# A change to a kernel

A Trainium2 kernel in raw Bass. Each change is traced through the code before it is run; then its result is given, and at the end why.

## The inputs

From the reference program:

~~~python
D_MODEL = 1024
BATCH = 1
SEQ = 128
DEPTH = 1
DEC_BATCH = 1
DEC_SEQ = 1024
PAST_LEN = 128
GRID_W = 64
D_MIX = D_MODEL
D_POOL = D_MIX // 2
D_LRU = D_MIX - D_POOL
D_IN = D_POOL + 2 * D_LRU
POOL_WINDOWS = (2, 4, 8, 16)
N_POOL_GROUPS = len(POOL_WINDOWS)
POOL_GROUP_W = D_POOL // N_POOL_GROUPS
N_LRU_HEADS = 8
LRU_HEAD_DIM = D_LRU // N_LRU_HEADS
CONV_W = 4
CONV_LEFT = CONV_W // 2
LRU_C = 8.0
N_EXPERTS = 16
EC_FACTOR = 2
D_EXPERT = 1024
N_MOD = 6
EPS = 1e-6
kernel_name = "hybrid_pool_rglru_ec_diffusion_step"
_drawn_inputs = setup_inputs
def setup_inputs(seed: int = 0) -> dict:
    key = jax.random.key(seed)
    ks = jax.random.split(key, 32)
    f32 = jnp.float32
    nrm = lambda k, shape, s: jax.random.normal(k, shape, f32) * s
    u = jax.random.uniform(ks[20], (DEPTH, 2, D_LRU), f32, 0.9, 0.999)
    sig = u ** (1.0 / LRU_C)
    lam = jnp.log(sig) - jnp.log1p(-sig)
    return {
        'x_prompt': nrm(ks[0], (BATCH, SEQ, D_MODEL), 1.0),
        'x_sample': nrm(ks[1], (DEC_BATCH, DEC_SEQ, D_MODEL), 1.0),
        'state_rglru': nrm(ks[2], (DEC_BATCH, DEPTH, 2, D_LRU), 0.5),
        'c': nrm(ks[3], (DEC_BATCH, D_MODEL), 1.0),
        'c_ctx': nrm(ks[4], (D_MODEL,), 1.0),
        'w_mod': nrm(ks[5], (DEPTH, D_MODEL, N_MOD * D_MODEL), 0.5 * D_MODEL ** -0.5),
        'b_mod': nrm(ks[6], (DEPTH, N_MOD * D_MODEL), 0.01),
        'g_norm_mix': 1.0 + nrm(ks[7], (DEPTH, D_MODEL), 0.02),
        'g_norm_ffn': 1.0 + nrm(ks[8], (DEPTH, D_MODEL), 0.02),
        'w_in': nrm(ks[9], (DEPTH, D_MODEL, D_IN), D_MODEL ** -0.5),
        'w_pool': nrm(ks[10], (DEPTH, N_POOL_GROUPS, POOL_GROUP_W, POOL_GROUP_W), POOL_GROUP_W ** -0.5),
        'pool_scale': 0.5 + nrm(ks[11], (DEPTH, D_POOL), 0.1),
        'w_conv': nrm(ks[12], (DEPTH, CONV_W, D_LRU), CONV_W ** -0.5),
        'b_conv': nrm(ks[13], (DEPTH, D_LRU), 0.01),
        'w_gate_a': nrm(ks[14], (DEPTH, 2, N_LRU_HEADS, LRU_HEAD_DIM, LRU_HEAD_DIM), LRU_HEAD_DIM ** -0.5),
        'b_gate_a': nrm(ks[15], (DEPTH, 2, N_LRU_HEADS, LRU_HEAD_DIM), 0.01),
        'w_gate_x': nrm(ks[16], (DEPTH, 2, N_LRU_HEADS, LRU_HEAD_DIM, LRU_HEAD_DIM), LRU_HEAD_DIM ** -0.5),
        'b_gate_x': nrm(ks[17], (DEPTH, 2, N_LRU_HEADS, LRU_HEAD_DIM), 0.01),
        'lru_lambda': lam,
        'w_out': nrm(ks[18], (DEPTH, D_MIX, D_MODEL), D_MIX ** -0.5),
        'w_router': nrm(ks[19], (DEPTH, D_MODEL, N_EXPERTS), D_MODEL ** -0.5),
        'w_exp_gate': nrm(ks[21], (DEPTH, N_EXPERTS, D_MODEL, D_EXPERT), D_MODEL ** -0.5),
        'w_exp_up': nrm(ks[22], (DEPTH, N_EXPERTS, D_MODEL, D_EXPERT), D_MODEL ** -0.5),
        'w_exp_down': nrm(ks[23], (DEPTH, N_EXPERTS, D_EXPERT, D_MODEL), D_EXPERT ** -0.5),
        'g_final': 1.0 + nrm(ks[24], (D_MODEL,), 0.02),
    }
def setup_inputs(seed=0):
    import zlib
    import numpy as np
    out = dict(_drawn_inputs(seed))
    spreads = {}
    factors = {'state_rglru': 2.879,
     'g_norm_mix': 5.114,
     'g_norm_ffn': 8.0,
     'pool_scale': 2.851,
     'b_gate_a': 8.0,
     'b_gate_x': 8.0,
     'g_final': 2.857}
    for name, (base, spread) in spreads.items():
        noise = np.random.default_rng([zlib.crc32(name.encode()), seed]).standard_normal(out[name].shape)
        drawn = base * np.exp(spread * noise) if base else spread * noise
        out[name] = __import__('jax').numpy.asarray(drawn.astype(out[name].dtype))
    for name, factor in factors.items():
        out[name] = (out[name] * factor).astype(out[name].dtype)
    return out
~~~

## The kernel

This version passes the check below. Parts that the changes do not touch are left out, as marked.

~~~python
from contextlib import ExitStack
import numpy as np
import concourse.bass as bass
from concourse import mybir
D = 1024
P = 128
KC = D // P
N_LAT, N_CTX = 1024, 128
T = N_LAT + N_CTX
NT = T // P
CTX_TILE = NT - 1
SEG = T // 3
GRID_W, GRID_H = 64, N_LAT // 64
PAD = 8
PW = GRID_W + 2 * PAD
PH = GRID_H + 2 * PAD
NG = 4
LC = 4
CONV_W = 4
NE, CAP_L, CAP_C = 16, 128, 16
CAP = CAP_L + CAP_C
EPS = 1e-6
UW = 256
UN = KC * UW
RAW = 6
TILES_A = 4
SPLIT = 4
UPE = 12
ROWS = {}
# ... lines 30 to 35 left out
SHIFT1, SCALE1, GATE1, SHIFT2, SCALE2, GATE2 = (8 * i for i in range(6))
NMOD1, NMOD2 = 8, 16
def hybrid_step_kernel(nc, x_prompt, x_sample, state_rglru, c, c_ctx, w_mod, b_mod, g_norm_mix, g_norm_ffn,
# ... lines 39 to 42 left out
    ACT = mybir.ActivationFunctionType
    ALU = mybir.AluOpType
    AX = mybir.AxisListType
# ... lines 46 to 53 left out
    JOB = {j: n for n, j in enumerate(j for j in order if j[0] != "M")}
    NJOBS = len(JOB)
    POOL_ORDER = (3, 2, 1, 0)
    IN_CHUNK = {"P": 0, "L": 4, "E": 8}
# ... lines 58 to 61 left out
        elif j[0] in IN_CHUNK:
# ... lines 63 to 66 left out
    UNIT = {u: n for n, u in enumerate(units)}
    OUT0 = UNIT[("out", 0)]
    MOE0 = len(units)
    def slot(n):
        return n % RAW
    def loads(n):
        return 16 * (n // RAW + 1)
    h_rows = nc.dram_tensor("h_rows", [T, D], f32).ap()
    y_rows = nc.dram_tensor("y_rows", [T, D], f32).ap()
    ctx = ExitStack()
    phase1, phase2, moe = ExitStack(), ExitStack(), ExitStack()
    def sb(name, shape, dt=f32, stack=ctx):
        return stack.enter_context(nc.sbuf_tensor(name, shape, dt))
    def sem(name):
        return ctx.enter_context(nc.semaphore(name))
    with ctx:
        ps = ctx.enter_context(nc.psum_tensor("ps", [P, 8, 512], f32))
# ... lines 84 to 93 left out
        mod = sb("mod", [P, 48, 2])
        scale_a = sb("scale_a", [P, KC, 2])
# ... lines 96 to 122 left out
        h_t = sb("h_t", [P, KC, T], stack=phase1)
# ... lines 124 to 135 left out
        UL, UC = 2, N_LAT + 5
# ... lines 137 to 145 left out
        NI = GRID_W + GRID_H + N_CTX
# ... lines 147 to 177 left out
        hid = sb("hid", [P, KC, 2, CAP], f32r, stack=moe)
        down, down_c = sb("down", [P, KC, CAP_L], stack=moe), sb("down_c", [P, KC, CAP_C], stack=moe)
        o_l = sb("o_l", [CAP_L, D], stack=moe)
        o_c = sb("o_c", [CAP_C, D], stack=moe)
        o_part = sb("o_part", [P, P], stack=moe)
        junk2 = sb("junk2", [P, D], stack=moe)
        g_fin = sb("g_fin", [P, D], stack=moe)
        moe.close()
        loaded = [sem(f"unit_loaded_{i}") for i in range(RAW)]
        rows_loaded, ident_loaded = sem("rows_loaded"), sem("ident_loaded")
        x_loaded = [sem(f"x_loaded_{t}") for t in range(NT)]
        small_loaded = sem("small_loaded")
        res_loaded = [sem(f"res_loaded_{i}") for i in range(2)]
        ones_ready = sem("ones_ready")
        vecs_turned, vecs_ready, silu_ready = sem("vecs_turned"), sem("vecs_ready"), sem("silu_ready")
        mods_done, mod1_ready, mod2_ready = sem("mods_done"), sem("mod1_ready"), sem("mod2_ready")
        mod_rows_ready, mod1_turned, part_ready = sem("mod_rows_ready"), sem("mod1_turned"), sem("part_ready")
        half_ready, sq_ready, rstd_ready, xn_ready = sem("half_ready"), sem("sq_ready"), sem("rstd_ready"), sem("xn_ready")
        job_done, job_read = sem("job_done"), sem("job_read")
        lam_act, lam_dve, rate_ready = sem("lam_act"), sem("lam_dve"), sem("rate_ready")
        pads_ready, up_ready, conv_done = sem("pads_ready"), sem("up_ready"), sem("conv_done")
        decay_ready, scan_done, gelu_used = sem("decay_ready"), sem("scan_done"), sem("gelu_used")
        box_ready, pooled = sem("box_ready"), sem("pooled")
        diag_ready, rows_spread, rows_kept = sem("diag_ready"), sem("rows_spread"), sem("rows_kept")
        state_turned, state_kept, state_stored = sem("state_turned"), sem("state_kept"), sem("state_stored")
        act_step, dve_step, pool_step = sem("act_step"), sem("dve_step"), sem("pool_step")
        w_out_hi, w_out_lo, y_out_hi, y_out_lo = (sem("w_out_hi"), sem("w_out_lo"), sem("y_out_hi"), sem("y_out_lo"))
        mix_done, mix_read, x1_ready = sem("mix_done"), sem("mix_read"), sem("x1_ready")
        sq2_ready, rstd2_ready, xn2_ready, hn2_ready = sem("sq2_ready"), sem("rstd2_ready"), sem("xn2_ready"), sem("hn2_ready")
        h_stored = [sem(f"h_stored_{i}") for i in range(2)]
        y_stored = [sem(f"y_stored_{i}") for i in range(2)]
        hn2_turned, hn2_t_ready, logits_done = sem("hn2_turned"), sem("hn2_t_ready"), sem("logits_done")
        max_ready, exp_ready, probs_ready = sem("max_ready"), sem("exp_ready"), sem("probs_ready")
        probs_turned, aff_ready = sem("probs_turned"), sem("aff_ready")
        top_ready, top_turned, routed = sem("top_ready"), sem("top_turned"), sem("routed")
        gi_ready, gathered, x_turned, xt_hi, xt_lo = (sem("gather_index_ready"), sem("gathered"), sem("x_turned"),
                                                      sem("xt_hi"), sem("xt_lo"))
# ... lines 215 to 228 left out
        SMALL = 16 * 12
        END_STEP = 8
        def tile(s):
            return slice(TILES[s] * P, (TILES[s] + 1) * P)
        LAG = 3
        def vec(name):
            a, b = ROWS[name]
            return vecs[:, a:b]
        def stream(t):
            return 1 if t == CTX_TILE else 0
        def unit_source(kind, u):
            w = {"mod": w_mod, "in": w_in, "out": w_out}[kind]
            return w[0, :, u * UW:(u + 1) * UW].rearrange("(k p) n -> p k n", p=P)
        def x_tile(t):
            return x_prompt[0, :, :] if t == CTX_TILE else x_sample[0, t * P:(t + 1) * P, :]
        def y_end(t):
            a = t % 2 * (KC // 2)
            return raw[:, slot(MOE0 + (UPE - RAW) + t // 2), a:a + KC // 2, :].rearrange("p k n -> p (k n)")
        def out_tile(t):
            return y_prompt[0, :, :] if t == CTX_TILE else y_sample[0, t * P:(t + 1) * P, :]
        TILES = list(range(NT - 1)) + [CTX_TILE]
# ... lines 250 to 254 left out
        EARLY_ROWS = ("c", "c_ctx", "g_mix", "g_ffn", "pool_scale")
        block = ctx.enter_context(nc.Block())
        @block.sync
        def _(sp):
            def wait_used(n):
                kind, u = units[n]
                if kind == "mod" and u < NMOD1:
                    sp.wait_ge(mods_done, u + 1)
                elif kind == "mod":
                    sp.wait_ge(part_ready, u - NMOD1 + 1)
                else:
                    sp.wait_ge(job_done, 1 + max(JOB[(x, k)] for x, a in IN_CHUNK.items() for k in range(4)
                                                 if (a + k) // 2 == u))
            def load_unit(n):
                kind, u = units[n]
                if n >= RAW:
                    wait_used(n - RAW)
                sp.dma_start(raw[:, slot(n), :, :], unit_source(kind, u)).then_inc(loaded[slot(n)], 16)
            for name, (a, b) in ROWS.items():
                if name not in EARLY_ROWS:
# ... lines 275 to 277 left out
            def load_residual(s):
                if s >= 2:
                    sp.wait_ge(x1_ready, s - 1)
                else:
                    sp.wait_ge(scan_done, 2 * LC)
                    sp.wait_ge(job_read, NJOBS)
                    sp.wait_ge(gelu_used, LC)
                    sp.wait_ge(pooled, NG)
                sp.dma_start(x_res[:, s % 2, :], x_tile(TILES[s])).then_inc(res_loaded[s % 2], 16)
            EXPERTS = {"g": w_exp_gate, "u": w_exp_up, "d": w_exp_down}
            def load_expert(e, j):
                kind, k = ("gu"[j % 2], j // 2) if j < 8 else ("d", j - 8)
                first = not isinstance(e, int)
                w = EXPERTS[kind]
                src = w[0, bass.ds(e, 1), :, k * UW:(k + 1) * UW] if first else w[0, e:e + 1, :, k * UW:(k + 1) * UW]
                sp.dma_start(raw[:, slot(MOE0 + j), :, :], src.rearrange("o (k p) n -> p (o k) n", p=P))\
                  .then_inc(loaded[slot(MOE0 + j)], 16)
# ... lines 295 to 301 left out
                load_expert(0, j)
            with sp.Fori(1, NE) as e:
                for j in range(UPE):
                    sp.wait_ge(lo_done, e * UPE + (j - RAW + 1))
                    load_expert(e, j)
            sp.dma_start(g_fin[:, :], g_final.partition_broadcast(P)).then_inc(g_fin_loaded, 16)
            sp.wait_ge(scattered, 32 * (NE - 1))
            for t in range(NT + 4):
                if t < NT:
                    if t % 2 == 0:
                        sp.wait_ge(lo_done, (NE - 1) * UPE + (UPE - RAW) + t // 2 + 1)
                    sp.dma_start(y_end(t), y_rows[t * P:(t + 1) * P, :]).then_inc(y_loaded[t], 16)
                if t >= 4:
                    sp.wait_ge(end_ready, t - 3)
                    sp.dma_start(out_tile(t - 4), y_end(t - 4)).then_inc(stored, 16)
            sp.wait_ge(stored, 16 * NT)
            sp.wait_ge(last_stored, 32)
            sp.wait_ge(state_stored, 16)
        @block.scalar
        def _(act):
            steps = [0]
            def link(ins):
                ins.then_inc(act_step, 1)
                steps[0] += 1
                act.wait_ge(act_step, steps[0])
            act.dma_start(ident[:, :], identity).then_inc(ident_loaded, 16)
            for name in EARLY_ROWS:
                a, b = ROWS[name]
                act.dma_start(rows_in[a:b, :], sources[name].rearrange("(r n) -> r n", n=P)).then_inc(rows_loaded, 16)
            act.dma_start(rows_st[:, :], state_rglru[0, 0].rearrange("r (k n) -> (r k) n", n=P)).then_inc(rows_loaded, 16)
            for t in range(NT):
                act.dma_start(x_in[:, t, :], x_tile(t)).then_inc(x_loaded[t], 16)
            act.wait_ge(vecs_ready, 2)
            a = ROWS["c"][0]
            act.activation(silu_c[:, :, :], vecs[:, a:a + 16].rearrange("p (s k) -> p k s", s=2), ACT.Silu)\
               .then_inc(silu_ready, 1)
            for t in range(NT):
# ... lines 339 to 343 left out
            act.wait_ge(lam_dve, 1)
            act.activation(lam_t[:, 3, :], lam_t[:, 2, :], ACT.Ln).then_inc(lam_act, 1)
            def bank_parts(j, dst):
                for n in range(3):
                    yield ps[:, 3 * (j % 2) + n, 0:SEG], dst[:, n * SEG:(n + 1) * SEG]
            def out_weight_high(u):
                if u == 0:
                    act.wait_ge(scan_done, 2 * LC)
                    act.wait_ge(pooled, NG)
                act.wait_ge(loaded[slot(OUT0 + u)], loads(OUT0 + u))
                act.activation(w_hi[:, u, :, :], raw[:, slot(OUT0 + u), :, :], ACT.Copy).then_inc(w_out_hi, 1)
            for job in order:
                if job[0] == "M":
                    continue
                j = JOB[job]
                kind, k = job[0], job[1]
                if job == ("E", LC - 1):
                    out_weight_high(0)
                if kind == "x":
                    if k == 0:
                        act.wait_ge(mod1_ready, 1)
                    act.wait_ge(job_done, j + 1)
                    for n, (a, b, s) in enumerate(((0, 512, 0), (512, N_LAT, 0), (N_LAT, T, 1))):
                        last_i = act.activation(h_t[:, k, a:b], ps[:, 3 * (j % 2) + n, 0:b - a], ACT.Identity,
                                                scale=scale_a[:, k, s:s + 1], bias=mod[:, SHIFT1 + k, s:s + 1])
                    last_i.then_inc(job_read, 1)
                elif kind == "L":
                    if k == 0:
                        act.wait_ge(up_ready, 1)
                    else:
                        act.wait_ge(conv_done, k)
                    act.wait_ge(job_done, j + 1)
                    b = 3 * (j % 2)
                    act.activation(up[:, UL:UL + SEG], ps[:, b, 0:SEG], ACT.Copy)
                    act.activation(up[:, UL + SEG:UL + 2 * SEG], ps[:, b + 1, 0:SEG], ACT.Copy)
                    act.activation(up[:, UL + 2 * SEG:UL + N_LAT], ps[:, b + 2, 0:N_LAT - 2 * SEG], ACT.Copy)
                    act.activation(up[:, UC:UC + N_CTX], ps[:, b + 2, N_LAT - 2 * SEG:SEG], ACT.Copy).then_inc(job_read, 1)
                elif kind == "P":
                    q = POOL_ORDER.index(k)
                    act.wait_ge(pads_ready, 1)
                    if q >= 2:
                        act.wait_ge(pooled, q - 1)
                    act.wait_ge(job_done, j + 1)
                    for n in range(3):
                        rows = (SEG if n < 2 else N_LAT - 2 * SEG) // GRID_W
                        at = n * SEG // GRID_W
                        act.activation(pad_l[:, q % 2, at:at + rows, PAD:PAD + GRID_W],
                                       ps[:, 3 * (j % 2) + n, 0:rows * GRID_W].rearrange("p (r w) -> p r w", w=GRID_W),
                                       ACT.Copy)
                    act.activation(pad_c[:, q % 2, PAD:PAD + N_CTX], ps[:, 3 * (j % 2) + 2, N_LAT - 2 * SEG:SEG],
                                   ACT.Copy).then_inc(job_read, 1)
                elif kind == "E":
                    if k > 0:
                        act.wait_ge(gelu_used, k)
                    else:
                        act.wait_ge(conv_done, LC)
                    act.wait_ge(job_done, j + 1)
                    for src, dst in bank_parts(j, gelu):
                        last_i = act.activation(dst, src, ACT.Gelu_apprx_tanh)
                    last_i.then_inc(job_read, 1)
                elif kind == "G":
                    _, k, r, ax = job
                    d = 2 * k + r
                    m = r * LC + k
                    if ax == 0:
                        if d > 0:
                            act.wait_ge(scan_done, d)
                        act.wait_ge(job_done, j + 1)
                        for src, dst in bank_parts(j, r_a):
                            last_i = act.activation(dst, src, ACT.Sigmoid, bias=vec("b_gate_a")[:, m:m + 1])
                        last_i.then_inc(job_read, 1)
                    else:
                        act.wait_ge(job_done, j + 1)
                        for src, dst in bank_parts(j, i_b):
                            last_i = act.activation(dst, src, ACT.Sigmoid, bias=vec("b_gate_x")[:, m:m + 1])
                        last_i.then_inc(job_read, 1)
                        act.wait_ge(rate_ready, 1)
                        act.wait_ge(job_read, JOB[("G", k, r, 0)] + 1)
                        link(act.activation(tau[:, :], r_a[:, :], ACT.Tanh, scale=rate[:, 0, m:m + 1]))
                        act.activation(r_a[:, :], r_a[:, :], ACT.Exp, scale=rate[:, 1, m:m + 1])
                        act.activation(tau[:, :], tau[:, :], ACT.Sqrt).then_inc(decay_ready, 1)
                elif kind == "O":
                    act.wait_ge(job_done, j + 1)
                    for src, dst in bank_parts(j, y_t[:, k, :]):
                        last_i = act.activation(dst, src, ACT.Copy, scale=vec("pool_scale")[:, k:k + 1])
                    last_i.then_inc(job_read, 1)
            def mixer_high(s):
                if s >= 2:
                    act.wait_ge(mix_done, s - 1)
                act.activation(y_hi[:, s % 2, :, 0:P], y_t[:, :, tile(s)], ACT.Copy).then_inc(y_out_hi, 1)
            for q in range(16):
# ... lines 435 to 440 left out
                if q == 7:
                    act.wait_ge(gelu_used, LC)
                    act.wait_ge(job_read, NJOBS)
                    act.wait_ge(part_ready, NMOD2)
                    mixer_high(0)
            mixer_high(1)
            for s in range(NT + 1):
# ... lines 448 to 459 left out
                if s < NT:
# ... lines 461 to 468 left out
                    for h in range(2):
                        last_i = act.activation(hn2_t[:, s % 2, 4 * h:4 * h + 4, :],
                                                ps[:, 4 + h, :].rearrange("p (k n) -> p k n", k=4), ACT.Copy)
                    last_i.then_inc(hn2_t_ready, 1)
            def split_high(e, j):
                m = e * UPE + j
                load_base = e * (16 * UPE // RAW)
                act.wait_ge(loaded[slot(MOE0 + j)], load_base + loads(MOE0 + j))
                if not (isinstance(e, int) and e == 0 and j < SPLIT):
                    act.wait_ge(unit_done, m + (1 - SPLIT))
                act.activation(split[:, j % SPLIT, 0, :, :], raw[:, slot(MOE0 + j), :, :], ACT.Copy).then_inc(hi_done, 1)
            def hidden_high(e, k):
                act.wait_ge(mul_done, e * 4 + (k + 1))
                if not (isinstance(e, int) and e == 0):
                    act.wait_ge(unit_done, e * UPE)
                act.activation(hid[:, 2 * k:2 * k + 2, 0, :], hid_f[:, k % 2, :, :], ACT.Copy).then_inc(hid_hi, 1)
            def after_product(e, j):
                if j < 8 and j % 2 == 0:
                    k = j // 2
                    act.wait_ge(psum_read, e * UPE + (j + 1))
                    if not (isinstance(e, int) and e == 0 and k < 2):
                        act.wait_ge(mul_done, e * 4 + (k - 1))
                    act.activation(gate_s[:, k % 2, :, :], gate_f[:, k % 2, :, :], ACT.Silu).then_inc(silu_done, 1)
                    if k > 0:
                        hidden_high(e, k - 1)
                elif j == 7:
                    hidden_high(e, 3)
            def input_high(e):
                act.wait_ge(x_turned, e + 1)
                act.activation(xt[:, :, 0, CAP_L:CAP], ps[:, 0, 0:KC * CAP_C].rearrange("p (k n) -> p k n", k=KC),
                               ACT.Copy).then_inc(xt_c_hi, 1)
                for h in range(2):
                    last_i = act.activation(xt[:, 4 * h:4 * h + 4, 0, 0:CAP_L],
                                            ps[:, 6 + h, :].rearrange("p (k n) -> p k n", k=4), ACT.Copy)
                last_i.then_inc(xt_hi, 1)
            def expert(e, is_first, is_last):
                for j in range(UPE):
                    if not (is_first and j < LAG):
                        split_high(e, j)
                    if j >= LAG:
                        after_product(e, j - LAG)
                    if j == 7 + LAG and not is_last:
                        input_high(e + 1)
                    if is_last and j >= END_STEP:
                        last_norm(j - END_STEP)
            def last_norm(t):
                act.wait_ge(y_loaded[t], 16)
                if t > 0:
                    act.wait_ge(sq3_ready, t)
                act.activation(junk2[:, :], y_end(t), ACT.Square, accum_out=sumsq[:, 2, t:t + 1]).then_inc(sq3_ready, 1)
# ... lines 519 to 536 left out
        def _(pool):
            steps = [0]
            def link(ins):
                ins.then_inc(pool_step, 1)
                steps[0] += 1
                pool.wait_ge(pool_step, steps[0])
# ... lines 543 to 545 left out
            def root(norm, t, ready, done, n=P):
                pool.wait_ge(ready, t + 1)
                x = rstd[0:n, norm, t:t + 1]
                link(pool.tensor_scalar(x, sumsq[0:n, norm, t:t + 1], 1.0 / D, EPS, ALU.mult, ALU.add))
                pool.tensor_tensor(x, x, half[0:n, :], ALU.pow).then_inc(done, 1)
            for t in range(NT):
                root(0, t, sq_ready, rstd_ready)
            pool.wait_ge(job_done, KC)
            pool.memset(w_gates[:, :, :, :, :], 0.0).then_inc(pool_step, 1)
            pool.memset(pad_l[:, :, :, :], 0.0).then_inc(pool_step, 1)
# ... lines 556 to 568 left out
            pool.dma_start(w_r[:, :, :], w_router[0].rearrange("(k p) e -> p k e", p=P)).then_inc(small_loaded, 16)
            pool.nop().then_inc(pads_ready, 1)
            def doubling(g, first, middle, final, take, size):
                spans, a, b = [], 0, size
                for s in range(g, -1, -1):
                    spans.insert(0, (a, b))
                    h = max(1, 2 ** (s - 1))
                    a, b = a - h, b + h
                src = first
                for s, (a, b) in enumerate(spans):
                    left, right = (1, 0) if s == 0 else (2 ** (s - 1), 2 ** (s - 1))
                    dst = final if s == g else take(middle[s % 2], a, b)
                    link(pool.tensor_tensor(dst, take(src, a - left, b - left), take(src, a + right, b + right), ALU.add))
                    src = middle[s % 2]
            def along_row(buf, a, b):
                return buf[:, :, PAD + a:PAD + b]
            def along_column(buf, a, b):
                return buf[:, PAD + a:PAD + b, :]
            def along_line(buf, a, b):
                return buf[:, PAD + a:PAD + b]
            wide = [b[:, 0:GRID_H * PW].rearrange("p (r w) -> p r w", w=PW) for b in box]
            high = [b[:, :].rearrange("p (r w) -> p r w", w=GRID_W) for b in box]
            for q, g in enumerate(POOL_ORDER):
                if q > 0:
                    pool.wait_ge(pooled, q)
                pool.wait_ge(job_read, JOB[("P", g)] + 1)
                doubling(g, pad_c[:, q % 2, :], box_c, along_line(box_c[g % 2], 0, N_CTX), along_line, N_CTX)
                doubling(g, pad_l[:, q % 2, :, :], wide, tall[:, PAD:PAD + GRID_H, :], along_row, GRID_W)
                doubling(g, tall, high, along_column(high[g % 2], 0, GRID_H), along_column, GRID_H)
                pool.nop().then_inc(box_ready, 1)
            pool.wait_ge(state_kept, 1)
            pool.dma_start(new_state[0, 0].rearrange("r (k n) -> (r k) n", n=P), st_rows[:, :])\
# ... lines 601 to 613 left out
            def pause(before):
                if not (isinstance(before, int) and before == 0):
                    pool.wait_ge(paused, before)
                pool.tensor_tensor(spare[:, 1:2], spare[:, 0:1], spare[:, 0:1], ALU.add).then_inc(paused, 1)
            def gather(e, paused_before):
                if not (isinstance(e, int) and e == 0):
                    pool.wait_ge(x_turned, e)
                pool.wait_ge(gi_ready, e + 1)
                pause(paused_before)
                pool.indirect_dma_start(x_l[:, :], None, h_rows, bass.IndirectOffsetOnAxis(ap=gi_lat[:, :], axis=0))\
                    .then_inc(gathered, 16)
                pool.indirect_dma_start(x_c[:, :], None, h_rows, bass.IndirectOffsetOnAxis(ap=gi_ctx[:, :], axis=0))\
                    .then_inc(gathered, 16)
            def scatter(e, paused_before):
                pool.wait_ge(out_scaled, e + 1)
                pause(paused_before)
                pool.indirect_dma_start(y_rows, bass.IndirectOffsetOnAxis(ap=si_lat[:, :], axis=0), o_l[:, :], None,
                                        compute_op=ALU.add).then_inc(scattered, 16)
                pool.indirect_dma_start(y_rows.rearrange("t (k n) -> (t k) n", n=P),
                                        bass.IndirectOffsetOnAxis(ap=si_ctx[:, :], axis=0), o_part[:, :], None,
                                        compute_op=ALU.add).then_inc(scattered, 16)
                pool.wait_ge(scattered, e * 32 + 32)
            gather(0, 0)
# ... lines 637 to 661 left out
        def _(dve):
            steps = [0]
            def link(ins):
                ins.then_inc(dve_step, 1)
                steps[0] += 1
                dve.wait_ge(dve_step, steps[0])
# ... lines 668 to 675 left out
            dve.wait_ge(lam_act, 1)
            dve.tensor_scalar(lam_t[:, 2, :], lam_t[:, 1, :], 1.0, None, ALU.add).then_inc(lam_dve, 1)
            dve.wait_ge(lam_dve, 1)
            link(dve.tensor_scalar(lam_t[:, 4, :], lam_t[:, 2, :], -1.0, None, ALU.add))
# ... lines 680 to 685 left out
            link(dve.tensor_tensor(lam_t[:, 3, :], lam_t[:, 3, :], lam_t[:, 1, :], ALU.mult))
            link(dve.tensor_scalar(lam_t[:, 0, :], vec("lam"), -1.0, 0.0, ALU.mult, ALU.max))
            link(dve.tensor_tensor(lam_t[:, 0, :], lam_t[:, 0, :], lam_t[:, 3, :], ALU.add))
            link(dve.tensor_scalar(rate[:, 0, :], lam_t[:, 0, :], 4.0, None, ALU.mult))
            dve.tensor_scalar(rate[:, 1, :], lam_t[:, 0, :], -8.0, None, ALU.mult).then_inc(rate_ready, 1)
            def add_bias(a, b):
                v = vecs[:, a:b].unsqueeze(2).broadcast_to([P, b - a, 2])
                link(dve.tensor_tensor(mod[:, a:b, :], ps[:, 6, 2 * a:2 * b].rearrange("p (k s) -> p k s", s=2), v, ALU.add))
            def one_plus_scale(a, g):
                return dve.scalar_tensor_tensor(out=scale_a[:, :, :], in0=mod[:, a:a + KC, :], scalar=1.0,
                                                in1=vec(g).unsqueeze(2).broadcast_to([P, KC, 2]),
                                                op0=ALU.add, op1=ALU.mult)
            for u in range(0, NMOD1, 2):
                dve.wait_ge(mods_done, u + 2)
                dve.tensor_copy(mod_rows[:, u * UW:(u + 2) * UW], ps[0:2, u // 2, :]).then_inc(mod_rows_ready, 1)
            dve.wait_ge(mod1_turned, 1)
            add_bias(0, 2 * NMOD1)
            one_plus_scale(SCALE1, "g_mix").then_inc(mod1_ready, 1)
            SEQS = ((UL, 0, N_LAT), (UC, N_LAT, N_CTX))
            def conv(k):
                w0 = ROWS["w_conv"][0]
                dve.wait_ge(job_read, JOB[("L", k)] + 1)
                if k >= 2:
                    dve.wait_ge(job_done, JOB[("G", k - 2, 1, 1)] + 1)
                for o, a, n in SEQS:
                    u = up[:, o - 2:o - 2 + n]
                    link(dve.tensor_scalar(xc[:, k % 2, a:a + n], u, vecs[:, w0 + k:w0 + k + 1],
                                           vec("b_conv")[:, k:k + 1], ALU.mult, ALU.add))
                for tap in range(1, CONV_W):
                    for i, (o, a, n) in enumerate(SEQS):
                        u = up[:, o - 2 + tap:o - 2 + tap + n]
                        ins = dve.scalar_tensor_tensor(out=xc[:, k % 2, a:a + n], in0=u,
                                                       scalar=vecs[:, w0 + LC * tap + k:w0 + LC * tap + k + 1],
                                                       in1=xc[:, k % 2, a:a + n], op0=ALU.mult, op1=ALU.add)
                        if tap == CONV_W - 1 and i == 1:
                            ins.then_inc(conv_done, 1)
                        elif i == 1:
                            link(ins)
            def scan(k, r):
# ... lines 725 to 733 left out
                    def run(x):
                        x = x[:, a:b]
                        return x if r == 0 else x[:, ::-1]
# ... lines 737 to 740 left out
                if r == 1:
                    dve.tensor_tensor(y_t[:, LC + k, :], y_t[:, LC + k, :], tau[:, :], ALU.add).then_inc(scan_done, 1)
                    dve.wait_ge(scan_done, d + 1)
                else:
                    dve.nop().then_inc(scan_done, 1)
            def pooling(g):
                q = POOL_ORDER.index(g)
# ... lines 748 to 759 left out
            def gated(k):
                dve.wait_ge(job_read, JOB[("E", k)] + 1)
                dve.tensor_tensor(y_t[:, LC + k, :], y_t[:, LC + k, :], gelu[:, 0:T], ALU.mult).then_inc(gelu_used, 1)
            def modulate(u):
# ... lines 764 to 782 left out
            def out_weight_low(u):
                dve.wait_ge(w_out_hi, u + 1)
                dve.tensor_tensor(w_lo[:, u, :, :], raw[:, slot(OUT0 + u), :, :], w_hi[:, u, :, :].bitcast(f32),
                                  ALU.subtract).then_inc(w_out_lo, 1)
            modulate(0)
            modulate(1)
            dve.wait_ge(job_done, KC)
            link(dve.memset(up[:, 0:UL], 0.0))
            link(dve.memset(up[:, UL + N_LAT:UC], 0.0))
# ... lines 792 to 829 left out
            def mixer_low(s):
                dve.wait_ge(y_out_hi, s + 1)
                dve.tensor_tensor(y_lo[:, :, tile(s)], y_t[:, :, tile(s)], y_hi[:, s % 2, :, 0:P].bitcast(f32), ALU.subtract)\
                   .then_inc(y_out_lo, 1)
            dve.wait_ge(mods_done, NMOD1 + NMOD2)
            add_bias(2 * NMOD1, 48)
            link(one_plus_scale(SCALE2, "g_ffn"))
            dve.nop().then_inc(mod2_ready, 1)
            dve.wait_ge(pooled, NG)
            for q in range(16):
# ... lines 840 to 856 left out
            def top_round(aff, work, best, index, n, rounds):
                src = aff if n == 0 else work[(n - 1) % 2]
                link(dve.max(best[:, 8 * n:8 * n + 8], src))
                ins = dve.max_index(index[:, 8 * n:8 * n + 8], best[:, 8 * n:8 * n + 8], src)
                if n < rounds - 1:
                    link(dve.match_replace(work[n % 2], best[:, 8 * n:8 * n + 8], src, -1.0))
                else:
                    link(ins)
            ROUNDS = CAP_L // 8
            done = [0]
            def rounds(n):
                for m in range(done[0], min(done[0] + n, 2 * ROUNDS)):
                    if m < ROUNDS:
                        top_round(aff_a[:, :], [w[:, 0:TILES_A * P] for w in aff_w], top_a, top_ai, m, ROUNDS)
                    else:
                        top_round(aff_b[:, :], [w[:, 0:N_LAT - TILES_A * P] for w in aff_w], top_b, top_bi, m - ROUNDS, ROUNDS)
                    done[0] += 1
            def softmax_max(t):
                dve.wait_ge(logits_done, t + 1)
                dve.tensor_reduce(logit_max[:, t:t + 1], ps[:, 6, 0:NE], AX.X, ALU.max, negate=True).then_inc(max_ready, 1)
            def softmax_rows(t):
                dve.wait_ge(exp_ready, t + 1)
                link(dve.reciprocal(prob_inv[:, t:t + 1], prob_sum[:, t:t + 1]))
                dve.tensor_scalar(probs[:, t, :], probs[:, t, :], prob_inv[:, t:t + 1], None, ALU.mult)\
                   .then_inc(probs_ready, 1)
            def affinities(t):
                dve.wait_ge(probs_turned, t + 1)
                a = TILES[t] * P
                dst = (aff_c[:, :] if TILES[t] == CTX_TILE else aff_a[:, a:a + P] if TILES[t] < TILES_A else
                       aff_b[:, a - TILES_A * P:a - TILES_A * P + P])
                dve.tensor_copy(dst, ps[0:NE, 7, 0:P]).then_inc(aff_ready, 1)
                dve.wait_ge(aff_ready, t + 1)
            for s in range(NT + 1):
                if s < NT:
# ... lines 891 to 899 left out
                    dve.wait_ge(mix_read, s + 1)
                    dve.tensor_tensor(x1[:, s % 2, :], x1[:, s % 2, :], x_res[:, s % 2, :], ALU.add).then_inc(x1_ready, 1)
                if s >= 1:
                    softmax_max(s - 1)
# ... lines 904 to 923 left out
            link(dve.tensor_copy(rev_bf[:, :], top_bi[:, ::-1]))
            dve.tensor_scalar(rev_bf[:, :], rev_bf[:, :], float(TILES_A * P), None, ALU.add).then_inc(top_ready, 1)
            link(dve.tensor_copy(top_cf[:, :], top_ci[:, :]))
            dve.tensor_scalar(top_cf[:, :], top_cf[:, :], float(N_LAT), None, ALU.add).then_inc(top_ready, 1)
            dve.wait_ge(top_turned, 6)
            link(dve.tensor_copy(pair[:, :, :], ps[:, 4, 0:4 * NE].rearrange("p (n e) -> p n e", n=4)))
            dve.tensor_tensor(g_lat[:, :], pair[:, 0, :], pair[:, 2, :], ALU.max).then_inc(routed, 1)
            dve.tensor_tensor(pair_d[:, 0, :], pair[:, 0, :], pair[:, 2, :], ALU.is_ge).then_inc(dve_step, 1)
            dve.tensor_tensor(pair_d[:, 1, :], pair[:, 1, :], pair[:, 3, :], ALU.subtract).then_inc(dve_step, 1)
# ... lines 933 to 944 left out
            dve.tensor_copy(g2_cols[:, :].rearrange("p (k n) -> p k n", n=CAP_C),
                            mod[:, GATE2:GATE2 + KC, 1].unsqueeze(2).broadcast_to([P, KC, CAP_C])).then_inc(rows_copied, 1)
            dve.wait_ge(routed, 5)
            def column(x, e):
                return x[:, e:e + 1] if isinstance(e, int) else x[:, bass.ds(e, 1)]
            def gather_index(e):
                dve.wait_ge(routed, 5)
                dve.tensor_copy(gi_lat[:, :], column(i_lat, e))
                dve.tensor_copy(gi_ctx[:, :], column(i_ctx, e)).then_inc(gi_ready, 1)
            def split_low(e, j):
                dve.wait_ge(hi_done, e * UPE + (j + 1))
                dve.tensor_tensor(split[:, j % SPLIT, 1, :, :], raw[:, slot(MOE0 + j), :, :],
                                  split[:, j % SPLIT, 0, :, :].bitcast(f32), ALU.subtract).then_inc(lo_done, 1)
            def hidden_low(e, k):
                dve.wait_ge(hid_hi, e * 4 + (k + 1))
                dve.tensor_tensor(hid[:, 2 * k:2 * k + 2, 1, :], hid_f[:, k % 2, :, :],
                                  hid[:, 2 * k:2 * k + 2, 0, :].bitcast(f32), ALU.subtract).then_inc(hid_lo, 1)
# ... lines 962 to 984 left out
            def input_c_low(e):
                dve.wait_ge(xt_c_hi, e + 1)
                dve.tensor_tensor(xt[:, :, 1, CAP_L:CAP], ps[:, 0, 0:KC * CAP_C].rearrange("p (k n) -> p k n", k=KC),
                                  xt[:, :, 0, CAP_L:CAP].bitcast(f32), ALU.subtract).then_inc(xt_c_lo, 1)
            def input_low(e):
                dve.wait_ge(xt_hi, e + 1)
                for h in range(2):
                    ins = dve.tensor_tensor(xt[:, 4 * h:4 * h + 4, 1, 0:CAP_L],
                                            ps[:, 6 + h, :].rearrange("p (k n) -> p k n", k=4),
                                            xt[:, 4 * h:4 * h + 4, 0, 0:CAP_L].bitcast(f32), ALU.subtract)
                ins.then_inc(xt_lo, 1)
            def scatter_index(e):
                dve.wait_ge(routed, 8)
                dve.tensor_copy(si_lat[:, :], column(i_lat, e))
                dve.tensor_copy(si_ctx[:, :], column(i_part, e))
                dve.tensor_copy(sg_lat[:, :], column(g_lat, e))
                dve.tensor_copy(sg_ctx[:, :], column(g_part, e)).then_inc(si_ready, 1)
# ... lines 1002 to 1040 left out
            def last_norm(t):
                dve.wait_ge(g_fin_loaded, 16)
                dve.wait_ge(rstd3_ready, t + 1)
                dve.scalar_tensor_tensor(out=y_end(t), in0=y_end(t), scalar=rstd[:, 2, t:t + 1], in1=g_fin[:, :],
                                         op0=ALU.mult, op1=ALU.mult).then_inc(end_ready, 1)
# ... lines 1046 to 1067 left out
            dve.wait_ge(out_scaled, NE)
            dve.tensor_tensor(x_l[:, :], x_l[:, :], o_l[:, :], ALU.add).then_inc(sum_ready, 1)
            dve.tensor_tensor(x_c[:, :], x_c[:, :], o_c[:, :], ALU.add).then_inc(sum_ready, 1)
            dve.wait_ge(sum_ready, 2)
            dve.wait_ge(rstd4_ready, 1)
# ... lines 1073 to 1078 left out
        def _(pe):
# ... lines 1080 to 1095 left out
            def modulate(u):
                pe.wait_ge(part_ready, u + 1)
                for i in range(2):
                    for s in range(2):
                        col = 2 * (2 * (NMOD1 + u) + i) + s
                        ins = pe.matmul(ps[:, 6, col:col + 1], part[:, u % 2, s, i * P:(i + 1) * P], ones[:, 0:1],
                                        start=True, stop=True)
                ins.then_inc(mods_done, 1)
            for job in order:
                if job[0] == "M":
                    if job[1] == 1:
                        pe.wait_ge(mod1_ready, 1)
                        pe.wait_ge(ones_ready, 1)
                    if job[1] > 0:
                        modulate(job[1] - 1)
                    continue
                j = JOB[job]
                b = 3 * (j % 2)
                if j >= 2:
                    pe.wait_ge(job_read, j - 1)
                kind, k = job[0], job[1]
                if kind == "x":
                    if k == 0:
                        pe.wait_ge(xn_ready, NT)
                    for t in range(NT):
                        ins = pe.transpose(ps[:, b + t // 4, (t % 4) * P:(t % 4 + 1) * P], x_in[:, t, k * P:(k + 1) * P],
                                           ident[:, :])
                    ins.then_inc(job_done, 1)
                elif kind in IN_CHUNK:
                    ch = IN_CHUNK[kind] + k
                    n = UNIT[("in", ch // 2)]
                    if job == ("L", 0):
                        pe.wait_ge(job_read, KC)
                    pe.wait_ge(loaded[slot(n)], loads(n))
                    for kk in range(KC):
                        for seg in range(3):
                            ins = pe.matmul(ps[:, b + seg, 0:SEG], raw[:, slot(n), kk, (ch % 2) * P:(ch % 2 + 1) * P],
                                            h_t[:, kk, seg * SEG:(seg + 1) * SEG], start=(kk == 0), stop=(kk == KC - 1))
                    ins.then_inc(job_done, 1)
                elif kind == "G":
                    _, k, r, ax = job
                    pe.wait_ge(small_loaded, SMALL)
                    pe.wait_ge(conv_done, k + 1)
                    for seg in range(3):
                        ins = pe.matmul(ps[:, b + seg, 0:SEG], w_gates[:, ax, r, k, :],
                                        xc[:, k % 2, seg * SEG:(seg + 1) * SEG], start=True, stop=True)
                    ins.then_inc(job_done, 1)
                else:
                    pe.wait_ge(pooled, POOL_ORDER.index(k) + 1)
                    for seg in range(3):
                        ins = pe.matmul(ps[:, b + seg, 0:SEG], w_p[:, k, :], y_t[:, k, seg * SEG:(seg + 1) * SEG],
                                        start=True, stop=True)
                    ins.then_inc(job_done, 1)
            modulate(NMOD2 - 1)
            pe.wait_ge(scan_done, 2 * LC)
# ... lines 1151 to 1154 left out
            for q in range(16):
# ... lines 1156 to 1158 left out
                pe.matmul(ps[:, 6 + q % 2, :], ones[:, :], box[q % 2][:, PH * GRID_W - 512:], start=True, stop=True)\
                  .then_inc(rows_spread, 1)
            pe.wait_ge(job_read, NJOBS)
            pe.wait_ge(gelu_used, LC)
            pe.wait_ge(rows_kept, 16)
            def out_product(s, half, chunks):
                for k in chunks:
                    hi, lo = y_hi[:, s % 2, k, 0:P], y_lo[:, k, tile(s)]
                    for n, (y, w) in enumerate(((hi, w_hi), (hi, w_lo), (lo, w_hi))):
                        ins = pe.matmul(ps[:, 2 * (s % 2) + half, :].rearrange("p (u n) -> p u n", u=2), y,
                                        w[:, 2 * half:2 * half + 2, k, :],
                                        start=(k == 0 and n == 0), stop=(k == KC - 1 and n == 2))
                if half == 1 and chunks[-1] == KC - 1:
                    ins.then_inc(mix_done, 1)
# ... lines 1173 to 1218 left out
            def turn_input(e):
                pe.wait_ge(gathered, e * 32 + 32)
                if not (isinstance(e, int) and e == 0):
                    pe.wait_ge(psum_read, e * UPE - 5)
                    if not (isinstance(e, int) and e == 1):
                        pe.wait_ge(out_scaled, e - 1)
                for k in range(KC):
                    pe.transpose(ps[:, 6 + k // 4, (k % 4) * P:(k % 4 + 1) * P], x_l[:, k * P:(k + 1) * P], ident[:, :])
                for k in range(KC):
                    ins = pe.transpose(ps[:, 0, k * CAP_C:(k + 1) * CAP_C], x_c[:, k * P:(k + 1) * P],
                                       ident[0:CAP_C, 0:CAP_C])
                ins.then_inc(x_turned, 1)
# ... lines 1231 to 1269 left out
            def expert(e, is_first, is_last):
                for j in range(UPE):
                    product(e, j, is_last)
                    if j == 0 and not is_first:
                        turn_rows(e - 1)
                    if j == 7 and not is_last:
                        turn_input(e + 1)
# ... lines 1277 to 1283 left out
_INS = ["x_prompt", "x_sample", "state_rglru", "c", "c_ctx", "w_mod", "b_mod", "g_norm_mix", "g_norm_ffn", "w_in",
        "w_pool", "pool_scale", "w_conv", "b_conv", "w_gate_a", "b_gate_a", "w_gate_x", "b_gate_x", "lru_lambda",
        "w_out", "w_router", "w_exp_gate", "w_exp_up", "w_exp_down", "g_final"]
_OUTS = [((1, N_CTX, D), "float32"), ((1, N_LAT, D), "float32"), ((1, 1, 2, LC * P), "float32")]
def window_counts():
    out = np.zeros((NG, GRID_W + GRID_H + N_CTX), np.float32)
    for g in range(NG):
        w, at = 2 ** (g + 1), 0
        for n in (GRID_W, GRID_H, N_CTX):
            t = np.arange(n)
            count = np.minimum(t + w - w // 2, n) - np.maximum(t - w // 2, 0)
            out[g, at:at + n] = 1.0 / count
            at += n
    return out
def kernel(**inputs):
# ... lines 1299 to 1305 left out
    for name in _INS + list(consts):
        a = np.ascontiguousarray(inputs[name] if name in inputs else consts[name])
        arrays[f"in_{name}_dram"] = a
        args.append(nc.dram_tensor(f"in_{name}_dram", a.shape, _mybir.dt.from_np(a.dtype), kind="ExternalInput").ap())
    for i, (shape, dtype) in enumerate(_OUTS):
        args.append(nc.dram_tensor(f"out_{i}_dram", shape, _mybir.dt.from_np(np.dtype(dtype)),
# ... lines 1312 to 1316 left out
~~~

## The check

Each version is built for the chip and then run in the instruction-level simulator with its race detector on. The run must end, and the outputs must be finite and agree with the reference within bounds. A version can fail by a data race, a semaphore race, a deadlock, NaN or inf, wrong values, a read of memory that it has not written, or a refusal by the build. The simulator fills memory that was never written with NaN and refuses most reads of bytes that still belong to an earlier tile.

## Change 1, to the kernel above

~~~diff
--- before.py
+++ after.py
@@ -193,6 +193,7 @@
         mods_done, mod1_ready, mod2_ready = sem("mods_done"), sem("mod1_ready"), sem("mod2_ready")
         mod_rows_ready, mod1_turned, part_ready = sem("mod_rows_ready"), sem("mod1_turned"), sem("part_ready")
         half_ready, sq_ready, rstd_ready, xn_ready = sem("half_ready"), sem("sq_ready"), sem("rstd_ready"), sem("xn_ready")
+        x_odd_read = sem("x_odd_read")
         job_done, job_read = sem("job_done"), sem("job_read")
         lam_act, lam_dve, rate_ready = sem("lam_act"), sem("lam_dve"), sem("rate_ready")
         pads_ready, up_ready, conv_done = sem("pads_ready"), sem("up_ready"), sem("conv_done")
@@ -317,6 +318,7 @@
             sp.wait_ge(stored, 16 * NT)
             sp.wait_ge(last_stored, 32)
             sp.wait_ge(state_stored, 16)
+        X_PARTS = ((0, 512, 0), (512, N_LAT, 0), (N_LAT, T, 1))
         @block.scalar
         def _(act):
             steps = [0]
@@ -359,11 +361,14 @@
                 kind, k = job[0], job[1]
                 if job == ("E", LC - 1):
                     out_weight_high(0)
-                if kind == "x":
+                if kind == "x" and k % 2:
+                    act.wait_ge(x_odd_read, k // 2 + 1)
+                    act.nop().then_inc(job_read, 1)
+                elif kind == "x":
                     if k == 0:
                         act.wait_ge(mod1_ready, 1)
                     act.wait_ge(job_done, j + 1)
-                    for n, (a, b, s) in enumerate(((0, 512, 0), (512, N_LAT, 0), (N_LAT, T, 1))):
+                    for n, (a, b, s) in enumerate(X_PARTS):
                         last_i = act.activation(h_t[:, k, a:b], ps[:, 3 * (j % 2) + n, 0:b - a], ACT.Identity,
                                                 scale=scale_a[:, k, s:s + 1], bias=mod[:, SHIFT1 + k, s:s + 1])
                     last_i.then_inc(job_read, 1)
@@ -701,6 +706,14 @@
             dve.wait_ge(mod1_turned, 1)
             add_bias(0, 2 * NMOD1)
             one_plus_scale(SCALE1, "g_mix").then_inc(mod1_ready, 1)
+            dve.wait_ge(mod1_ready, 1)
+            for k in range(1, KC, 2):
+                j = JOB[("x", k)]
+                dve.wait_ge(job_done, j + 1)
+                for n, (a, b, s) in enumerate(X_PARTS):
+                    ins = dve.tensor_scalar(h_t[:, k, a:b], ps[:, 3 * (j % 2) + n, 0:b - a], scale_a[:, k, s:s + 1],
+                                            mod[:, SHIFT1 + k, s:s + 1], ALU.mult, ALU.add)
+                ins.then_inc(x_odd_read, 1)
             SEQS = ((UL, 0, N_LAT), (UC, N_LAT, N_CTX))
             def conv(k):
                 w0 = ROWS["w_conv"][0]
~~~

### Trace

1. The diff, hunk by hunk.
- Hunk 1 adds the semaphore `x_odd_read`.
- Hunk 2 names the tuple `X_PARTS`: columns 0:512 and 512:1024 with stream 0, columns 1024:1152 with stream 1.
- Hunk 3 (ScalarE): for odd `k`, the three activations become `act.wait_ge(x_odd_read, k // 2 + 1)` and `act.nop().then_inc(job_read, 1)`. Even `k` keeps its activations.
- Hunk 4 (VectorE): after `mod1_ready`, a loop over k = 1, 3, 5, 7 reads `ps` banks `3 * (j % 2) + n`, `scale_a` and `mod`, writes `h_t[:, k, a:b]`, waits on `job_done` and increments `x_odd_read`.

2. Job numbers and banks. `order` is built in lines left out. The printed `pe.wait_ge(job_read, KC)` at `("L", 0)` and `pool.wait_ge(job_done, KC)` fit the x jobs being jobs 0 to 7, so j = k. Even jobs then use banks 0-2 and odd jobs banks 3-5. TensorE writes tile t to bank `b + t // 4`: tiles 0-3 to b, 4-7 to b+1, tile 8 to columns 0:128 of b+2. VectorE reads `0:b - a`, which is 512, 512 and 128 columns. Every column read was written by that job's transposes.

3. Legality of the new `tensor_scalar`. The input is one fp32 PSUM tensor, the output is fp32 SBUF, and the two pointer scalars are `[128, 1]` fp32 slices. The Trainium skill, "PSUM — Partial Sum Buffer", allows VectorE one tensor input from PSUM and does not count pointer scalars. The two scalars share a dtype and all operands start at partition 0. The ops `mult` then `add` give x·scale + shift, the same formula as Identity with scale and bias.

4. Are `scale_a` and `mod` ready? `add_bias` writes `mod[:, 0:16, :]` inside `link`, which waits for completion. `one_plus_scale` writes `scale_a` and carries `mod1_ready`. The new `dve.wait_ge(mod1_ready, 1)` follows it, so the same-engine read-after-write is closed by a semaphore. `SHIFT1 + k` is at most 7, inside 0:16.

5. Does VectorE read a bank before TensorE finishes? `dve.wait_ge(job_done, j + 1)` waits for 2, 4, 6, 8. Only TensorE increments `job_done`, on each job's last transpose, and matmuls complete in program order. Value j + 1 therefore means job j has landed. ScalarE meanwhile reads banks 0-2, disjoint from 3-5, and `add_bias` read bank 6 earlier.

6. Can the waits cycle? TensorE job 0 needs `xn_ready` at 9, whose increments are in lines left out. The passing VectorE order has lines 668-697 before `mod1_ready`, and the new loop comes after. If `xn_ready` were raised by VectorE after that point, the new loop would block. The printed VectorE code after it is `modulate(0)`, `modulate(1)`, then `dve.wait_ge(job_done, KC)`; `modulate` is left out in part and raises `part_ready`. TensorE's `modulate(job[1] - 1)` waits on `part_ready`, so an ("M", 1) job placed among the x jobs would wait on VectorE's `modulate(0)`, which now follows the x loop. The position of M jobs in `order` is not printed, and the verdict does not rest on it.

7. The increments of `job_read`, run by hand on the ScalarE queue.
- k = 0: wait `job_done` ≥ 1, three activations on banks 0-2, the third carries `job_read` +1.
- k = 1: wait `x_odd_read` ≥ 1, then a nop carries `job_read` +1.
- k = 2: TensorE has `pe.wait_ge(job_read, j - 1)`, which is `job_read` ≥ 1, and then overwrites banks 0-2.
The question is whether value 1 still means that job 0's activations have completed.

8. In the passing code every `job_read` increment of the x jobs rides on an activation. Now every second one rides on a nop. The Trainium skill, "PSUM — Partial Sum Buffer", states that a nop runs on the sequencer and waits only for earlier instructions to be dispatched, not completed, so an increment on a trailing nop is not a completion signal. The nop for k = 1 is ordered after `x_odd_read` ≥ 1 and nothing else.

9. Does `x_odd_read` ≥ 1 imply that job 0's activations are complete? VectorE's k = 1 work depends on `mod1_ready` and `job_done` ≥ 2. TensorE job 1 has no `job_read` wait, since the guard is `j >= 2`. No chain leads from ScalarE's job 0 activations to `x_odd_read`. ScalarE does not wait on `job_read` before the nop either. The nop's increment and the third activation's increment are thus unordered. Both engines are released by the same `mod1_ready`, so they run side by side, and either can finish first.

10. The consequence at TensorE job 2. `job_read` ≥ 1 can be met by the activation of job 0 or by the nop of job 1. If the nop comes first, TensorE's transposes write banks 0-2 while ScalarE may still read them for `h_t[:, 0, :]`. The wait itself, which two different increments can meet, precedes those writes.

11. Middle and last trips. Job 3 waits for 2: only jobs 0 and 1 can have counted unless job 2 is read, and job 2's increment is issued after the nop, so this one holds. Job 4 waits for 3. The nop for k = 3 needs `x_odd_read` ≥ 2, hence job 3, hence `job_read` ≥ 2, which does not include job 2's read. The count 3 can be jobs 0, 1 and the nop of 3, with job 2's activations in flight. Job 6 (value 5) repeats this. At `("L", 0)` the wait for 8 needs all eight increments, so `h_t` is complete there: each nop follows the VectorE completion it waited for.

12. The nops elsewhere differ. `dve.nop().then_inc(mod2_ready, 1)` follows a `link` and is the sole increment of its semaphore. `box_ready` nops follow `link` waits as well. The new nop has no such wait on the activation ahead of it that raises the same semaphore.

13. Removed waits. For odd k ScalarE drops `job_done` ≥ j + 1, and it no longer touches PSUM there; VectorE holds that wait. No SBUF or PSUM is added. One semaphore joins a list below the 256 on the core, of which some are reserved.

14. Weighing. Operands, values and VectorE's own ordering are sound. A deadlock through the M jobs depends on unprinted lines and is not counted. The fault shown by printed lines is the unordered pair of increments on `job_read`, first met at TensorE's `pe.wait_ge(job_read, 1)` before job 2. The lack of ordering is structural and present on every schedule. The PSUM race on banks 0-2 comes after that wait and needs the nop to win. The forecast is a semaphore race on `job_read`, with a data race on banks 0-2 as second.

Verdict before the run: it fails with a semaphore race (chance of passing: 22 in 100).

### Result

The version failed with a semaphore race.

~~~text
SemaphoreRace: Activation (I-334) increments semaphore 136:job_read from 1 to 2 and is not ordered after PE (I-3135)'s wait for it >= 1, which can be met by Activation (I-332) (incremented it to 1) and also by this update: on hardware the wait may pass after either.
~~~

## Trying a fix

Steps 7 to 10 found it: I-332 is likely job 0's last activation, I-334 the nop for k = 1, and PE I-3135 the wait for `job_read` >= 1 before job 2. Each x increment after the first needs a ScalarE wait for all earlier ones.

~~~diff
--- before.py
+++ after.py
@@ -362,4 +362,6 @@
                 if job == ("E", LC - 1):
                     out_weight_high(0)
+                if kind == "x" and k > 0:
+                    act.wait_ge(job_read, j)
                 if kind == "x" and k % 2:
                     act.wait_ge(x_odd_read, k // 2 + 1)
~~~

With `act.wait_ge(job_read, j)`, each nop comes after the activations counted before it, and each later x activation after the nop, so TensorE's wait for j - 1 stands for reads that finished. The earlier increments already lie ahead in ScalarE's order, so the wait adds no cycle. The main risk is a hidden deadlock: if an M job lies among the later x jobs, TensorE would wait for VectorE's `modulate(0)`, now behind the x loop. Chance of passing: 80 in 100.

The patched version passed the check.

The run confirms the cause: with the wait added, the check passes, though the patched version was not run on a chip. The patch cures the fault and keeps VectorE's share of the x jobs; ScalarE gives up moving on before its earlier reads have counted. "Each x increment after the first needs a ScalarE wait" is too wide: before the change each rode on an activation, with no such wait, and that version passed. The M-job risk was a guess at left-out lines.

## Why change 1 failed

An increment that a wait did not count is safe when it is ordered after the wait, or after the increments that the wait counted; the nop's was ordered after neither. The nop rule comes from the Trainium skill, "PSUM — Partial Sum Buffer". Before the change job 1's increment rode on an activation in ScalarE's FIFO behind job 0's.

A run on a chip could go wrong: transposes could hit banks ScalarE still reads, which that page calls a collision; not run.

The trace in hindsight. The forecast before the run was right, and steps 8 to 10 decided it. Step 2 inferred j = k from `KC` waits because `order` is left out; the wait for ≥ 1 in the message fits it. Step 6's deadlock doubt rested on left-out lines; the patched version keeps the VectorE loop where it was and ends, which settles it for the simulator. The possible race on banks 0-2 at jobs 2, 4 and 6 is closed in the patched version: the counts 1, 3 and 5 that those jobs wait for now include the read of the even job two before.

To carry over. When part of a job sequence moves to another engine and a nop relays its completion into a shared counting semaphore, check, for each wait that does not count the nop's increment, whether that increment is ordered after the wait or after the increments that the wait counts; it races only when it is ordered after neither.
